# A change to a kernel

A Trainium2 kernel in raw Bass. Each change is traced through the code before it is run; then its result is given, and at the end why.

## The inputs

From the reference program:

~~~python
D_MODEL = 1024
BATCH = 1
SEQ = 512
DEPTH = 2
N_MIXERS = 2
N_META = 16
EXPAND = 2
E_POOL = EXPAND * D_MODEL
POOL_WINDOWS = (2, 4, 8, 16)
N_POOL_GROUPS = len(POOL_WINDOWS)
POOL_GROUP_DIM = E_POOL // N_POOL_GROUPS
E_HGRN = EXPAND * D_MODEL
HGRN_HEAD_DIM = 128
N_HGRN_HEADS = E_HGRN // HGRN_HEAD_DIM
CHUNK = 64
PAD_FRONT = (-N_META) % CHUNK
N_POOL_LAYERS = (DEPTH + 1) // 2
N_HGRN_LAYERS = DEPTH // 2
EPS = 1e-6
DEPTH_2 = 1
MLA_HEADS = 8
MLA_Q_RANK = 384
MLA_KV_RANK = 256
MLA_NOPE_DIM = 64
MLA_ROPE_DIM = 32
MLA_V_DIM = 64
MLA_QK_DIM = MLA_NOPE_DIM + MLA_ROPE_DIM
FOX_HEADS = 8
FOX_HEAD_DIM = 64
FOX_WIDTH = FOX_HEADS * FOX_HEAD_DIM
MIX_WIDTH = MLA_HEADS * MLA_V_DIM + FOX_WIDTH
ROPE_THETA = 10000.0
BLOCK_Q = 128
IN_SPLITS = (MLA_Q_RANK, MLA_KV_RANK, MLA_ROPE_DIM, FOX_WIDTH, FOX_WIDTH, FOX_WIDTH, FOX_HEADS)
IN_WIDTH = sum(IN_SPLITS)
PEER_HEADS = 8
N_KEYS = 128
N_EXPERTS = N_KEYS * N_KEYS
PEER_QDIM = 256
PEER_HALF = PEER_QDIM // 2
def setup_inputs(seed=0):
    out = dict(first_inputs(seed))
    for name, value in second_inputs(seed + 1).items():
        if name != "x":
            out[name + "_2"] = value
    return out
def setup_inputs(seed=0):
    import zlib
    import numpy as np
    out = dict(_drawn_inputs(seed))
    spreads = {}
    factors = {'b_ada_2': 5.865,
     'norm1_g_2': 8.0,
     'mla_qa_g_2': 8.0,
     'mla_kva_g_2': 8.0,
     'mla_q_g_2': 8.0,
     'mla_k_g_2': 8.0,
     'fox_q_g_2': 8.0,
     'fox_k_g_2': 8.0,
     'norm2_g_2': 6.728}
    for name, (base, spread) in spreads.items():
        noise = np.random.default_rng([zlib.crc32(name.encode()), seed]).standard_normal(out[name].shape)
        drawn = base * np.exp(spread * noise) if base else spread * noise
        out[name] = __import__('jax').numpy.asarray(drawn.astype(out[name].dtype))
    for name, factor in factors.items():
        out[name] = (out[name] * factor).astype(out[name].dtype)
    return out
~~~

## The kernel

This version passes the check below. Parts that the changes do not touch are left out, as marked.

~~~python
from contextlib import ExitStack
import numpy as np
import concourse.bass as bass
from concourse import mybir
ALU = mybir.AluOpType
ACT = mybir.ActivationFunctionType
F32 = mybir.dt.float32
F32R = mybir.dt.float32r
BF16 = mybir.dt.bfloat16
I32 = mybir.dt.int32
U32 = mybir.dt.uint32
AX_X = mybir.AxisListType.X
ds = bass.ds
P = 128
D = 1024
KC = D // P
SEQ = 512
META = 16
T = META + SEQ
HALF = T // 2
TT = SEQ // P
# ... lines 22 to 27 left out
HEADS = 16
LEVELS = (1, 2, 4, 8, 16, 32, 64)
CHUNKS = [(0, META)] + [(META + P * j, P) for j in range(TT)]
AH = 8
Q_RANK, KV_RANK, NOPE, ROPE, VD = 384, 256, 64, 32, 64
QK = NOPE + ROPE
# ... lines 34 to 43 left out
TOPK = 16
GRP = 2
GT = 64
ROWS = [("norm_w", 16), ("pool_scale", 16), ("hgrn_o_norm", 16), ("hgrn_lb_logits", 32), ("final_norm_w", 8),
        ("norm1_g_2", 8), ("norm2_g_2", 8), ("mla_qa_g_2", 3), ("mla_kva_g_2", 2), ("c_2", 8)]
COL, _n = {}, 0
for _name, _rows in ROWS:
    COL[_name] = _n
# ... lines 52 to 54 left out
class Chain:
    def __init__(self, eng, sem):
        self.eng, self.sem, self.n, self.base = eng, sem, 0, 0
    def link(self, ins):
        ins.then_inc(self.sem, 1)
        self.n += 1
        self.eng.wait_ge(self.sem, self.base + self.n)
    def enter(self, turn, per_turn):
        self.before, self.per_turn = self.base + self.n, per_turn
        self.base, self.n = turn * per_turn + self.before, 0
    def leave(self, turns):
        assert self.n == self.per_turn, (self.sem, self.n)
# ... lines 67 to 72 left out
class Phase:
    def __init__(self, nc, name):
        self.nc, self.name, self.ctx = nc, name, ExitStack()
# ... lines 76 to 80 left out
    def sb(self, name, shape, dt=F32):
        return self.ctx.enter_context(self.nc.sbuf_tensor(f"{self.name}_{name}", shape, dt))
    def ps(self, name, shape, dt=F32):
        return self.ctx.enter_context(self.nc.psum_tensor(f"{self.name}_{name}", shape, dt))
    def sem(self, name):
        sem = self.nc.alloc_semaphore(name=f"{self.name}_{name}")
        used_semaphores.append(sem)
        return sem
# ... lines 89 to 91 left out
class Norm:
    def __init__(self, keep, ph, x, out, gain, tokens, total, sums, rs, shift=None, parts=None,
                 spans=None):
        self.keep, self.x, self.out, self.gain, self.tokens, self.total = keep, x, out, gain, tokens, total
        self.sums, self.shift, self.parts, self.spans = sums, shift, parts, spans or [(0, tokens)]
        self.rs, self.warm = rs, ph.sb("n_warm", [P, 1])
        self.summed, self.rooted, self.own, self.scaled, self.ready, self.low = (
            ph.sem(s) for s in ("n_summed", "n_rooted", "n_own", "n_scaled", "n_ready", "n_low"))
    def pe(self, pe):
        half = self.tokens // 2
        for h in range(2):
            last = pe.matmul(self.sums[:, h, 0:half], self.keep["ones"][:, :], self.total[:, h * half:(h + 1) * half],
                             start=True, stop=True)
        last.then_inc(self.summed, 1)
    def act(self, act):
        act.activation(self.warm[:, :], self.keep["eps"][:, 0:1], ACT.Sqrt)
        act.wait_ge(self.summed, 1)
        act.activation(self.rs[:, :].rearrange("p (h t) -> p h t", h=2), self.sums[:, :, 0:self.tokens // 2], ACT.Sqrt,
                       bias=self.keep["eps"][:, 0:1], scale=1.0 / D).then_inc(self.rooted, 1)
        self.shifts(act, 0)
    def shifts(self, act, span):
        a, b = self.spans[span]
        for c in range(KC):
            act.wait_ge(self.scaled, span * KC + c + 1)
            if self.shift is not None:
                act.activation(self.out[:, c, a:b], self.out[:, c, a:b], ACT.Identity, bias=self.shift(c))\
                   .then_inc(self.ready, 1)
            else:
                act.activation(self.parts[0][:, c], self.out[:, c, :], ACT.Copy).then_inc(self.ready, 1)
    def dve(self, dve, span):
        a, b = self.spans[span]
        dve.wait_ge(self.rooted, 1)
        dve.reciprocal(self.rs[:, a:b], self.rs[:, a:b]).then_inc(self.own, 1)
        dve.wait_ge(self.own, span + 1)
        for c in range(KC):
            dve.scalar_tensor_tensor(out=self.out[:, c, a:b], in0=self.x[:, c, a:b], scalar=self.gain(c),
                                     in1=self.rs[:, a:b], op0=ALU.mult, op1=ALU.mult).then_inc(self.scaled, 1)
    def pool(self, pool):
        if self.parts:
            for c in range(KC):
                pool.wait_ge(self.ready, c + 1)
# ... lines 133 to 187 stand in the diff
    turns = D // P
    nsp = len(spans)
    tokens = spans[-1][0] + spans[-1][1]
    ak = KC // 2
    by_dve = kc * 5 // 8
    nt = len(totals)
    with Phase(nc, name) as ph:
        once = begun and "rl" in begun
        w = [None if early else ph.sb("w0", [P, kc, P])[:, :, :], ph.sb("w1", [P, kc, P])[:, :, :]]
        done = begun["rows"] if begun else 0
        wh = [begun["wh"] if begun and not once else ph.sb("wh0", [P, kc, P], F32R)[:, :, :],
              ph.sb("wh1", [P, kc, P], F32R)[:, :, :]]
        wl = [begun["wl"] if begun and not once else ph.sb("wl0", [P, kc, P], F32R)[:, :, :],
              ph.sb("wl1", [P, kc, P], F32R)[:, :, :]]
        wh0, wl0 = (begun["wh"], begun["wl"]) if once else (wh[0], wl[0])
        rh = begun["rh"] if begun else ph.sb("rh", [P, kc, tokens], F32R)
        rl = begun["rl"] if once else ph.sb("rl", [P, kc, tokens], F32R)
        aw = ph.sb("aw", [P, 2, ak, ADA_COLS if ada else 1])
        acc = ph.sb("acc", [P, 2, ADA_COLS if ada else 1])
        sq = ph.sb("sq", [P, nt, tokens])
        ps = ph.ps("ps", [P, 2, nsp, 512])
        pa = ph.ps("pa", [P, 2, 512])
        w_in = [ph.sem("w_in0"), ph.sem("w_in1")]
        aw_in = [ph.sem("aw_in0"), ph.sem("aw_in1")]
        (summed, taken, wh_done, wl_done, rh_done, rl_done, rl_done2, aw_used, acc_done, a_summed, own, sq_done,
         sq_added) = (
            ph.sem(s) for s in "summed taken wh_done wl_done rh_done rl_done rl_done2 aw_used acc_done a_summed own "
                               "sq_done sq_added".split())
        if early:
            w[0], w_in[0] = early
        if once:
            w_in[0] = begun["loaded"]
        blk = ph.block()
        view = weight.rearrange("(k p) n -> p k n", p=P)
# ... lines 222 to 252 left out
        def _(pe):
            pe.sem_inc(summed, 2)
            def partitions(m, b):
                pe.wait_ge(acc_done, m + 1)
                for c in range(ADA_COLS // P):
                    last = pe.matmul(pa[:, b, c:c + 1], acc[:, b, c * P:(c + 1) * P], keep["ones"][:, 0:1],
                                     start=True, stop=True)
                last.then_inc(a_summed, 1)
            def products(b, k, j, x, y):
                for s, (at, n) in enumerate(spans):
# ... lines 263 to 265 left out
            def step(m, b, i, first):
                pe.wait_ge(taken, (m + 1) * nsp)
                if first:
                    pe.wait_ge(wh_done, 1)
                    for j, (x, y) in enumerate(((wh0, rh), (wl0, rh), (wh0, rl))):
# ... lines 271 to 282 left out
                else:
                    pe.wait_ge(wl_done, m + 3)
                    for k in range(kc):
                        for j, (x, y) in enumerate(((wh[b], rh), (wh[b], rl), (wl[b], rh))):
                            last = products(b, k, j, x, y)
                last.then_inc(summed, 1)
# ... lines 289 to 294 left out
        def _(act):
            def high(m, b, i):
                act.wait_ge(w_in[b], (i + 1) * 16)
                act.wait_ge(summed, m + 1)
                act.activation(wh[b], w[b], ACT.Copy).then_inc(wh_done, 1)
            def squares(m, b):
                for j, (gain, total) in enumerate(totals):
# ... lines 302 to 304 left out
                    act.activation(sq[:, j], target(m), ACT.Square, scale=gain(m) if gain else 1.0)\
# ... lines 306 to 339 left out
        def _(dve):
            ch = Chain(dve, own)
# ... lines 342 to 348 left out
            def add(m, b):
                dve.wait_ge(a_summed, m + 1)
                n = ADA_COLS // P
                to = keep["mod"][:, ds((m + ada[1] * turns) * n, n)]
                dve.tensor_tensor(to, pa[:, b, 0:n], to, ALU.add)
            def add_squares(m):
                for j, (gain, total) in enumerate(totals):
                    dve.wait_ge(sq_done, m * nt + (j + 1))
                    dve.wait_ge(sq_added, m * nt + (j + 1))
                    dve.tensor_tensor(total[:, :], total[:, :], sq[:, j], ALU.add).then_inc(sq_added, 1)
            def step(m, b, i, first):
# ... lines 360 to 373 left out
                dve.wait_ge(summed, m + 3)
# ... lines 375 to 380 left out
            for gain, total in totals:
                dve.memset(total[:, :], 0.0).then_inc(sq_added, 1)
# ... lines 383 to 396 left out
    at = g * 512 + m * P
# ... lines 398 to 401 left out
def pool_phase(nc, io, keep, raw, uh2, ul2, next_w):
# ... lines 403 to 407 left out
    with Phase(nc, "pool") as ph:
# ... lines 409 to 424 left out
        w_in = [ph.sem(f"w_in{b}") for b in range(STAGES)]
        (inv_in, x_in, rows_in, consts_in, cols_in) = (ph.sem(s) for s in "inv_in x_in rows_in consts_in cols_in".split())
        (turned, cols_done, x_taken, squared, sq_added, norm_summed, rooted, rs_done, shifted, exped, next_high,
         wh_done, wl_done, xh_done, xl_done, summed, v_taken, g_taken, g_ready, d_taken, pooled, uh_done, ul_done,
         uh2_done, ul2_done, own) = (
            ph.sem(s) for s in "turned cols_done x_taken squared sq_added norm_summed rooted rs_done shifted exped next_high "
# ... lines 431 to 433 left out
        both = lambda a: a.rearrange("p (h t) -> p h t", h=2)
        hT, cols, total, lb = keep["hT"], keep["cols"], keep["total"], keep["lb"]
# ... lines 436 to 449 left out
        def _(sp):
            for t in range(TT):
                sp.dma_start(x_rows(t), io["x"][0, t * P:(t + 1) * P, :]).then_inc(x_in, 16)
            for to, src in list(row_loads())[1:6]:
                sp.dma_start(to, src).then_inc(rows_in, 16)
# ... lines 455 to 457 left out
            sp.dma_start(inv[:, :, :], io["k_inv_count"].rearrange("(a g) t -> a g t", a=1)
                         .to_broadcast([P, NG, T])).then_inc(inv_in, 16)
# ... lines 460 to 479 left out
        def _(pe):
            ident = keep["ident"]
# ... lines 482 to 488 left out
            for c in range(KC):
                if c == 4:
                    pe.wait_ge(rows_in, 16 * (len(ROWS) + 2))
                    pe.transpose(ps[:, 1, 0, 0:NROWS], prows, ident[0:NROWS, 0:NROWS]).then_inc(turned, 1)
                    pe.transpose(ps[:, 0, 0, 0:48], brows, ident[0:48, 0:48]).then_inc(turned, 1)
# ... lines 494 to 503 left out
            for n, (g, part, m) in enumerate(units):
# ... lines 505 to 520 left out
                else:
# ... lines 522 to 526 left out
                    elif n == 3:
                        pe.wait_ge(rooted, 1)
# ... lines 529 to 531 left out
                last.then_inc(summed, 1)
# ... lines 533 to 540 left out
        def _(act):
            def high(n):
# ... lines 543 to 545 left out
                if n >= 2:
                    act.wait_ge(summed, n - 1)
# ... lines 548 to 551 left out
            for to, src in list(row_loads())[:1] + list(row_loads())[6:]:
                act.dma_start(to, src).then_inc(rows_in, 16)
# ... lines 554 to 557 left out
            for c in range(KC):
# ... lines 559 to 561 left out
                act.activation(xh[:, c], hT[:, c, :], ACT.Copy, scale=gain(c)).then_inc(xh_done, 1)
            high(1)
            for c in range(KC):
# ... lines 565 to 568 left out
                act.activation(sq[:, c % 2], hT[:, c, :], ACT.Square).then_inc(squared, 1)
            high(3)
            act.wait_ge(norm_summed, 1)
            act.activation(both(rs), ps[:, 3, :, 0:HALF], ACT.Sqrt, bias=keep["eps"][:, 0:1], scale=1.0 / D)\
               .then_inc(rooted, 1)
            for n, (g, part, m) in enumerate(units):
                act.wait_ge(summed, n + 1)
# ... lines 576 to 594 left out
        def _(pool):
            gains = keep["gains"]
            col = lambda a: a.rearrange("(p a) -> p a", a=1)
            for c, name, rows in ((G_Q, "mla_q_g_2", QK), (G_K, "mla_k_g_2", QK), (G_BF, "b_f_2", AH)):
                pool.dma_start(gains[0:rows, c:c + 1], col(io[name])).then_inc(cols_in, 16)
            for c, name in ((G_FQ, "fox_q_g_2"), (G_FK, "fox_k_g_2")):
                for r in (0, FD):
                    pool.dma_start(gains[r:r + FD, c:c + 1], col(io[name])).then_inc(cols_in, 16)
# ... lines 603 to 619 left out
        def _(dve):
            ch = Chain(dve, own)
            for c in range(KC):
                if c == 4:
                    dve.wait_ge(turned, 5)
                    dve.tensor_copy(cols[:, :], ps[:, 1, 0, 0:NROWS]).then_inc(cols_done, 1)
# ... lines 626 to 631 left out
                dve.tensor_copy(hT[:, c, META:T], ps[:, 2 + c % 4 // 2, c % 2, :]).then_inc(x_taken, 1)
# ... lines 633 to 652 left out
            dve.wait_ge(rooted, 1)
            dve.reciprocal(rs, rs).then_inc(rs_done, 1)
            dve.wait_ge(rs_done, 1)
            dve.wait_ge(inv_in, 16)
            for g, window in enumerate(WINDOWS):
                for m in range(GC):
                    v = vp[m % 2]
                    dve.wait_ge(summed, 12 * g + m + 1)
# ... lines 661 to 677 left out
                for m in range(GC):
                    n = 12 * g + 4 + m
                    dve.wait_ge(summed, n + 1)
# ... lines 681 to 683 left out
                for m in range(GC):
                    n = 12 * g + 8 + m
                    dve.wait_ge(summed, n + 1)
# ... lines 687 to 705 left out
def hgrn_phase(nc, io, keep, hx, whl, wo, wo_in, og, w, w_in, masks, masks_in, ahead):
# ... lines 707 to 710 left out
    F, Q, GATE, I = range(4)
    PARTS = {Q: 0, F: 1, I: 2, GATE: 3}
    with Phase(nc, "hgrn") as ph:
# ... lines 714 to 733 left out
        (wh_done, wl_done, projected, proj_taken, own, sig_done, f_done, ln_done, k_done, cum_done,
         diff_done, exp_done, kq_done, kdiff_done, eb_done, hats_done, turned, kt_done, sc0_done, sc0_taken,
         sc_done, sc_masked, sc_added, v_turned, vt_done, kv_done, states_done, o_done, sq_done, ss_done,
         root_done, head_done, passed, row_done) = (
            ph.sem(s) for s in (
# ... lines 739 to 742 left out
        norm = Norm(keep, ph, keep["hT"], og[:, HEADS - KC:HEADS, :],
# ... lines 744 to 747 left out
        both = lambda a: a.rearrange("p (h t) -> p h t", h=2)
# ... lines 749 to 791 left out
        def _(pool):
# ... lines 793 to 796 left out
            def levels(n, b, some):
                pool.wait_ge(k_done, n + 1)
                pool.wait_ge(proj_taken, n * 4 + (Q + 1))
                for l in some:
# ... lines 801 to 805 left out
                    e, to = blocks(e_[:, l % 3], d, at), blocks(kq[:, l], d, at)
# ... lines 807 to 824 left out
        def _(act):
# ... lines 826 to 830 left out
            def decays(n, b):
                for l, d in enumerate(LEVELS):
# ... lines 833 to 838 left out
                    act.activation(e[:, :, :d], x[:, :, :d], ACT.Exp, scale=-1.0).then_inc(exp_done, 1)
                act.activation(qh[:, b], b_[:, :], ACT.Exp)
                act.activation(ebe[:, b, :], b_[:, META + P - 1:META + 3 * P:P], ACT.Exp).then_inc(eb_done, 1)
                act.wait_ge(kdiff_done, n + 1)
                act.activation(kh[:, :], kh[:, :], ACT.Exp).then_inc(eb_done, 1)
            def past_o(n, o_):
# ... lines 845 to 850 left out
                act.activation(osq[:, META:], pS[:, 0, :], ACT.Square).then_inc(sq_done, 1)
            def root(n, rs):
                act.wait_ge(ss_done, n + 1)
                act.activation(rs[:, 0:META], pM[:, 0, META:2 * META], ACT.Sqrt, bias=keep["eps"][:, 0:1],
                               scale=1.0 / P)
                act.activation(rs[:, META:], pS[:, 1, :], ACT.Sqrt, bias=keep["eps"][:, 0:1],
                               scale=1.0 / P).then_inc(root_done, 1)
            def step(n, b, ahead):
# ... lines 859 to 861 left out
                if has(n, 0):
                    act.wait_ge(v_turned, n + 1)
                    act.activation(vt[:, 1:, :], pp[:, 1, 0, :].rearrange("p (j v) -> p j v", j=TT), ACT.Copy)
                    act.activation(vt[0:META, 0, :], pp[0:META, 1, 1, 0:P], ACT.Copy).then_inc(vt_done, 1)
# ... lines 866 to 907 left out
        def _(pe):
            def project(n, part, begin=0, end=KC):
# ... lines 910 to 917 left out
                for c in range(begin, end):
                    if isinstance(n, int) and n == 0 and part == F:
                        pe.wait_ge(norm.low, c + 1)
# ... lines 921 to 932 left out
            def squares(n):
                pe.wait_ge(sq_done, n + 1)
                pe.matmul(pM[:, 0, META:2 * META], keep["ones"][:, :], osq[:, 0:META], start=True, stop=True)
                pe.matmul(pS[:, 1, :], keep["ones"][:, :], osq[:, META:], start=True, stop=True).then_inc(ss_done, 1)
            def scores(n, b, l):
# ... lines 938 to 945 left out
                to = bank_of(n, l)
# ... lines 947 to 978 left out
            def mixed(n, b):
# ... lines 980 to 982 left out
                for j in range(TT):
                    t = slice(j * P, (j + 1) * P)
                    pe.matmul(pS[:, 0, t], vt[:, 1 + j, :], sm[:, t], start=True, stop=False)
                    last = pe.matmul(pS[:, 0, t], state[:, j, :], qh[:, b, META + j * P:META + (j + 1) * P],
# ... lines 987 to 1029 left out
            norm.pe(pe)
# ... lines 1031 to 1033 left out
        def _(dve):
            ch = Chain(dve, own)
            lb = keep["lb"]
            c0 = COL["hgrn_o_norm"]
# ... lines 1038 to 1044 left out
            def sums(n):
# ... lines 1046 to 1051 left out
            def difference(n, l):
# ... lines 1053 to 1057 left out
                n_b = (T - at) // (2 * d)
                dve.tensor_tensor(blocks(dif[:, l % 2], d, at), x, x[:, :, d - 1:d].to_broadcast([P, n_b, 2 * d]),
                                  ALU.subtract).then_inc(diff_done, 1)
            def to_end(n):
                if has(n, 1):
                    dve.wait_ge(turned, n)
                end = b_[:, META - 1:META]
                dve.tensor_tensor(kh[:, 0:META], end.to_broadcast([P, META]), b_[:, 0:META], ALU.subtract)
                x = b_[:, META:KT].rearrange("p (j t) -> p j t", t=P)
                dve.tensor_tensor(kh[:, META:].rearrange("p (j t) -> p j t", t=P),
                                  x[:, :, P - 1:P].to_broadcast([P, TT - 1, P]), x, ALU.subtract)\
# ... lines 1069 to 1074 left out
            def mask(n, l):
# ... lines 1076 to 1078 left out
                if l == 0:
                    dve.tensor_tensor(four(sm[:, :]), four(bank_of(n, 0)), masks[:, 0:1, :].to_broadcast([P, TT, P]),
                                      ALU.mult).then_inc(sc_masked, 1)
                    dve.wait_ge(sc_masked, n * NL + 1)
                else:
# ... lines 1084 to 1087 left out
                    dve.tensor_tensor(packed(prod[:, :]), packed(bank_of(n, l)[:, 0:SEQ // 2]),
                                      only.to_broadcast([P, TT, m, d]), ALU.mult).then_inc(sc_masked, 1)
                    dve.wait_ge(sc_masked, n * NL + (l + 1))
                    to = seconds(sm[:, :], d)
                    ch.link(dve.tensor_tensor(to, to, prod[:, :].rearrange("p (m x) -> p m x", x=d), ALU.add))
            def mask_short(n):
                dve.wait_ge(sc0_done, n + 1)
                ch.link(dve.tensor_tensor(s0m[:, :, :], pM[0:META, 1, 0:NL0 * META].rearrange("p (l t) -> p l t", l=NL0),
                                          masks[0:META, 0:NL0, 0:META], ALU.mult))
# ... lines 1097 to 1107 left out
            def scaled(n, o_=o_, rs=rs):
                dve.wait_ge(root_done, n + 1)
                ch.link(dve.reciprocal(rs[:, :], rs[:, :]))
                ch.link(dve.scalar_tensor_tensor(out=rs[:, :], in0=o_[:, :], scalar=keep["cols"][:, ds(n + c0, 1)],
# ... lines 1112 to 1114 left out
            def step(n, b, ahead):
# ... lines 1116 to 1122 left out
                if ahead >= 1:
                    sums(n + 1)
# ... lines 1125 to 1134 left out
                    if kind == "m" and has(n, 0):
                        mask(n, int(l))
                if has(n, 0):
                    dve.sem_inc(sc_added, 1)
                    states(n, b)
                if has(n, 1):
                    scaled(n - 1)
                if ahead >= 1:
                    hats(n + 1, 1 - b)
            dve.sem_inc(head_done, 1)
            norm.dve(dve, 0)
            def last_step(n, b):
                dve.wait_ge(o_done, n)
                mask(n, 0)
                mask(n, 1)
                mask_short(n)
                for l in range(2, NL):
                    mask(n, l)
                dve.sem_inc(sc_added, 1)
                states(n, b)
                scaled(n - 1)
            walk(dve, lambda n, b, ahead: step(n, b, ahead) if ahead else last_step(n, b), ch, 13)
            scaled(HEADS - 1, last_o, last_rs)
def latent_phase(nc, io, keep, hm, la, oT, w, wl, w_in, wl_in, weighted, ahead):
    n_lat = (Q_RANK + KV_RANK) // P
    with Phase(nc, "latent") as ph:
        z, ex, lf, fc = (ph.sb(s, [AH, SEQ]) for s in ("z", "ex", "lf", "fc"))
        ones_row = ph.sb("ones_row", [AH, SEQ])
        pos_i = ph.sb("pos_i", [QK, SEQ], I32)
        ang, turns, red = (ph.sb(s, [QK, SEQ]) for s in ("ang", "turns", "red"))
        inv_freq = ph.sb("inv_freq", [QK, 1])
# ... lines 1166 to 1172 stand in the diff
        @blk.sync
        def _(sp):
            ahead(sp)
            sp.dma_start(pos_i[:, :], io["positions_2"].to_broadcast([QK, SEQ])).then_inc(k_in, 16)
            sp.dma_start(inv_freq[:, :], io["k_inv_freq"]).then_inc(k_in, 16)
            sp.dma_start(la["rot"][:, :], io["k_rot"]).then_inc(k_in, 16)
            sp.dma_start(la["pair"][:, :], io["k_pair"]).then_inc(k_in, 16)
            sp.dma_start(la["causal"][:, :], io["k_causal"]).then_inc(k_in, 16)
            sp.dma_start(la["sel"][:, :], io["k_sel"]).then_inc(k_in, 16)
        @blk.tensor
        def _(pe):
            norm.pe(pe)
            for kind, m in tiles:
                rows = {"f": AH, "k": QK, "l": P}[kind]
                pe.wait_ge(wl_in if kind == "f" else w_in, 16)
                for k in range(KC):
                    if kind == "f":
                        pe.wait_ge(norm.ready, k + 1)
                    lhs = wl[:, k, :] if kind == "f" else \
                        w[:, k, FQ_AT - QK:FQ_AT] if kind == "k" else w[:, k, m * P:(m + 1) * P]
                    last = pe.matmul(pr[0:rows, m, :], lhs, hm[:, k, :], start=k == 0, stop=k == KC - 1)
                last.then_inc(summed, 1)
        @blk.scalar
        def _(act):
            norm.act(act)
            for i, (kind, m) in enumerate(tiles):
                if kind == "f":
                    continue
                act.wait_ge(summed, i + 1)
                if kind == "k":
                    act.activation(la["kpe"][NOPE:QK, :], pr[NOPE:QK, m, :], ACT.Copy)
# ... lines 1204 to 1207 left out
                act.activation(la["lat"][:, m, :], pr[:, m, :], ACT.Copy)
                act.activation(oT[:, m, :], pr[:, m, :], ACT.Square)
                if m == 4:
                    act.wait_ge(z_done, 2)
                    act.activation(ex[:, :], ex[:, :], ACT.Exp, scale=-1.0).then_inc(ex_done, 1)
                    act.wait_ge(ex_done, 1)
                    act.activation(ex[:, :], ex[:, :], ACT.Ln, bias=1.0).then_inc(ln_done, 1)
        @blk.vector
        def _(dve):
            ch = Chain(dve, own)
            L, F = la["left"], la["right"]
            norm.dve(dve)
# ... lines 1220 to 1226 left out
            ch.link(dve.tensor_scalar(gains[0:QK, G_Q:G_Q + 1], gains[0:QK, G_Q:G_Q + 1], float(QK) ** -0.5, None, ALU.mult))
            ch.link(dve.tensor_scalar(gains[:, G_FQ:G_FQ + 1], gains[:, G_FQ:G_FQ + 1], float(FD) ** -0.5, None, ALU.mult))
            dve.wait_ge(summed, 1)
            ch.link(dve.tensor_scalar(z[:, :], pr[0:AH, 6, :], gains[0:AH, G_BF:G_BF + 1], None, ALU.add))
# ... lines 1231 to 1249 left out
            norm.residual(dve)
# ... lines 1251 to 1257 left out
def attention_phase(nc, io, keep, la, hm, oT, wm, wkv, wf, wm_in, wf_in):
    with Phase(nc, "attn") as ph:
        U, N = 2 * TT, AH
        mla = [p % 2 == 1 for p in range(N)]
        raw, sq = ph.sb("raw", [P, 4, SEQ]), ph.sb("sq", [P, 4, SEQ])
        rs, rsq = ph.sb("rs", [P, 2, SEQ]), ph.sb("rsq", [P, 2, TT])
        fraw, fsq, frs = (ph.sb(s, [P, 2, SEQ]) for s in ("fraw", "fsq", "frs"))
        turn, cos = ph.sb("turn", [P, 2, QK]), ph.sb("cos", [P, 2, SEQ])
        qk, fq, fk = ph.sb("qk", [P, 4, SEQ]), ph.sb("fq", [P, 2, SEQ]), ph.sb("fk", [P, 2, SEQ])
        ident, causal = ph.sb("ident", [P, P], F32R), ph.sb("causal", [P, P], F32R)
        tmp = ph.sb("tmp", [P, SEQ])
        v = ph.sb("v", [P, 2, TT, P])
        pr_, pT = ph.sb("p", [P, 3, SEQ]), ph.sb("pT", [P, 2, SEQ])
        nm, sums = ph.sb("nm", [P, U]), ph.sb("sums", [P, U])
        pr = ph.ps("pr", [P, 3, 512])
# ... lines 1273 to 1275 left out
        (filled, a_taken, v_taken, squared, fsquared, fnrm_done, qk_done, own, s_done, nm_done, e_done, p_done,
         t_done, pt_done, o_taken, right_done, pv_done, kpe_done, cos_done, gain_done, lat_summed, lat_rooted, lat_done, consts_done) = (
            ph.sem(s) for s in ("filled a_taken v_taken squared fsquared fnrm_done qk_done own s_done nm_done e_done "
# ... lines 1279 to 1281 left out
        gains, cols = keep["gains"], keep["cols"]
# ... lines 1283 to 1285 left out
        M_SLOTS = [[("raw", 0), ("raw", 2)], [("raw", 1), ("raw", 3), ("rot", 0)], [("ones", r) for r in order],
                   [("v", 0)], [("rot", 2)], [], [("rot", 1)], [("rot", 3)]]
        M_DVE = [[], [("rot", 0)], [], [("norm", 0), ("norm", 1), ("norm", 2)], [("rot", 2)], [("norm", 3)], [("rot", 1)],
                 [("rot", 3)]]
        F_SLOTS = [[("raw", 0)], [("raw", 1)], [("ones", 0), ("ones", 1)], [("v", 0)], [("v", 1)], [("v", 2)], [("v", 3)], []]
# ... lines 1291 to 1294 left out
        place = {e: g for g, e in enumerate(seq)}
        by_act = {e: i for i, e in enumerate(e for e in seq if e[1] != "rot")}
        by_dve = {e: i for i, e in enumerate(e for e in seq if e[1] == "rot")}
# ... lines 1298 to 1301 left out
        def bank(e):
            return pr[:, place[e] % 3, :]
# ... lines 1304 to 1309 left out
        def _(sp):
            for p in range(2, N):
# ... lines 1312 to 1318 left out
                else:
                    sp.wait_ge(filled, place[p - 2, "v", 0] + 1)
                    view = io["w_in_2"].rearrange("(k p) n -> p k n", p=P)
                    for m, at in enumerate((FQ_AT, FK_AT, FV_AT)):
                        sp.dma_start(wf[:, m], view[:, :, at + i * P:at + (i + 1) * P]).then_inc(wf_in, 16)
        @blk.tensor
        def _(pe):
            def fill(e):
# ... lines 1327 to 1329 left out
                to = bank(e)
                if g >= 3 and (kind != "v" or r == 0):
                    pe.wait_ge(*taken(seq[g - 3]))
                if mla[p] and kind == "raw":
# ... lines 1334 to 1338 left out
                    for c in range(n_k):
                        lhs = wm[:, c, r * QK:(r + 1) * QK] if r < 2 else wkv[:, c, (r - 2) * P:(r - 2) * P + NOPE]
                        last = pe.matmul(to[0:m, :], lhs, la["lat"][:, c if r < 2 else 3 + c, :],
                                         start=c == 0, stop=c == n_k - 1)
                elif kind == "raw":
                    if r == 0:
                        pe.wait_ge(wf_in, (i + 1) * 48)
                    for c in range(KC):
                        last = pe.matmul(to, wf[:, r, c, :], hm[:, c, :], start=c == 0, stop=c == KC - 1)
# ... lines 1348 to 1435 left out
        def _(pool):
            for p in range(N):
                i = p // 2
                if not mla[p]:
                    for r in range(2):
                        pool.wait_ge(*taken((p, "raw", r)))
                        if i:
                            pool.wait_ge(filled, place[p - 2, "ones", r] + 1)
                        pool.tensor_tensor(fsq[:, r, :], fraw[:, r, :], fraw[:, r, :], ALU.mult).then_inc(fsquared, 1)
                    continue
                for r in order:
                    pool.wait_ge(*taken((p, "raw", r)))
                    if i:
                        pool.wait_ge(filled, place[p - 2, "ones", r] + 1)
# ... lines 1450 to 1455 left out
        def _(act):
            def take(e):
# ... lines 1458 to 1478 left out
                else:
                    ins = act.activation(rs[0:QK, r - 2, :], src[0:QK, :], ACT.Sqrt, bias=keep["eps"][0:QK, 0:1],
                                         scale=1.0 / QK)
# ... lines 1482 to 1486 left out
            def exps(g):
# ... lines 1488 to 1490 left out
                scale = rsq[:, u // TT, g % TT:g % TT + 1] if mla[g // U] else 1.0
# ... lines 1492 to 1494 left out
                act.activation(pr_[:, g % 3, 0:n], pS[:, g % 3, 0:n], ACT.Exp, bias=nm[:, u:u + 1], scale=scale,
                               accum_out=sums[:, u:u + 1]).then_inc(e_done, 1)
# ... lines 1497 to 1519 left out
            for i, g in enumerate((G_Q, G_K)):
                gain = gains[0:QK, g:g + 1]
                act.activation(turn[0:QK, i, :], la["rot"][:, :], ACT.Copy, scale=gain).then_inc(gain_done, 1)
                act.activation(cos[0:QK, i, :], la["cos"][:, :], ACT.Copy, scale=gain).then_inc(gain_done, 1)
# ... lines 1524 to 1527 left out
        def _(dve):
            ch = Chain(dve, own)
            def entries(p, slot):
                i = p // 2
                for kind, r in (M_DVE if mla[p] else F_DVE)[slot]:
# ... lines 1533 to 1537 left out
                    elif kind == "norm" and mla[p]:
                        dve.wait_ge(*taken((p, "ones", r)))
                        root = rsq[:, r, :] if r < 2 else rs[0:QK, r - 2, :]
                        ch.link(dve.reciprocal(root, root))
                    elif kind in ("low", "high"):
                        dve.wait_ge(*taken((p, "ones", r)))
# ... lines 1544 to 1560 left out
            def largest(g):
# ... lines 1562 to 1564 left out
                to = nm[:, u:u + 1]
# ... lines 1566 to 1571 left out
            def scaled(g):
# ... lines 1573 to 1589 left out
            dve.tensor_copy(ident[:, :], keep["ident"][:, :]).then_inc(consts_done, 1)
# ... lines 1591 to 1599 left out
def peer_phase(nc, io, keep, h2, out, w, w_in, load):
# ... lines 1601 to 1605 left out
    UNITS = TT * PH
    AHEAD = 2
    with Phase(nc, "peer") as ph:
# ... lines 1609 to 1617 left out
        at = ph.sb("at", [P, 2, TOPK], U32)
# ... lines 1619 to 1622 left out
        ex, total = ph.sb("ex", [P, UNITS, TOPK]), ph.sb("total", [P, UNITS])
# ... lines 1624 to 1631 left out
        py = ph.ps("py", [P, D])
# ... lines 1633 to 1635 left out
        uv_in = [ph.sem(f"uv_in{b}") for b in range(DEPTH)]
        (k_in, sk_in, projected, q_taken, scored, c_taken, searched, own, hit_in, hit_out, idx_done, top_done, ex_done,
         h_turned, dotted, gelu_done, w_done, diag_done, v_used, v_added, x_turned, x_taken, scaled, y_taken,
         stored0, stored1) = (
            ph.sem(s) for s in "k_in sk_in projected q_taken scored c_taken searched own hit_in hit_out idx_done top_done ex_done "
# ... lines 1641 to 1643 left out
        norm = Norm(keep, ph, keep["xT"], h2,
# ... lines 1645 to 1652 left out
        xT, mod, ident = keep["xT"], keep["mod"], keep["ident"]
# ... lines 1654 to 1697 left out
        def _(dve):
            low = -3.0e38
            noted = [0]
            def note(ins):
                ins.then_inc(own, 1)
                noted[0] += 1
            def need():
                dve.wait_ge(own, noted[0])
            def route(r, piece):
# ... lines 1707 to 1756 left out
                elif piece == 10:
                    need()
                    where = atf[:, :, :].rearrange("p j (a k) -> p j a k", a=1).to_broadcast([P, 2, TOPK, TOPK])
                    dve.tensor_tensor(hit[:, r % 2], where,
                                      place[:, :, :].rearrange("p (j a) k -> p j a k", j=1)
                                      .to_broadcast([P, 2, TOPK, TOPK]), ALU.is_equal).then_inc(hit_in, 1)
# ... lines 1763 to 1799 left out
            def add(n):
# ... lines 1801 to 1804 left out
                if n % (PH * TOPK) == SHARE - 1:
                    if n >= SHARE:
                        dve.wait_ge(scaled, 2 * (s // PH))
# ... lines 1808 to 1812 left out
            def store(t):
# ... lines 1814 to 1818 left out
                dve.tensor_tensor(rows[:, t % 2, :], py[:, :], running[:, :], ALU.add).then_inc(scaled, 1)
                dve.wait_ge(scaled, 2 * t + 1)
                dve.tensor_tensor(rows[:, t % 2, :], rows[:, t % 2, :], g2[:, :], ALU.mult).then_inc(scaled, 1)
                dve.wait_ge(scaled, 2 * t + 2)
# ... lines 1823 to 1855 left out
        def _(act):
# ... lines 1857 to 1869 left out
            def exps(r):
                act.wait_ge(top_done, r + 1)
                act.activation(ex[:, r, :], top[:, r % 2, :], ACT.Exp, bias=ntop[:, r % 2, :],
                               accum_out=total[:, r:r + 1]).then_inc(ex_done, 1)
# ... lines 1874 to 1919 left out
        def _(pe):
# ... lines 1921 to 1928 left out
            def project(n, j, span):
# ... lines 1930 to 1935 left out
                for half in range(2) if j is None else (j,):
                    to = pQ[:, half * P:(half + 1) * P] if j is None else pQ[:, a:b]
                    for c in range(KC):
                        if i == 0 and half == 0:
                            pe.wait_ge(norm.ready, c + 1)
                        if i == 2:
                            pe.wait_ge(norm.ready, KC + c + 1)
# ... lines 1943 to 2033 left out
def program(nc, io, out, debug=None, stop=99):
    with Phase(nc, "keep") as ph:
        keep = {
            "ident": ph.sb("ident", [P, P]), "ones": ph.sb("ones", [P, P]), "eps": ph.sb("eps", [P, 1]),
            "gains": ph.sb("gains", [P, 5]), "cols": ph.sb("cols", [P, NROWS]), "mod": ph.sb("mod", [P, 48]),
            "lb": ph.sb("lb", [P, 2, EC]), "silu_c": ph.sb("silu_c", [P, KC]), "xT": ph.sb("xT", [P, KC, SEQ]), "total": ph.sb("total", [P, T]),
        }
        nc_keep[0] = keep
        cols = keep["cols"]
        def col(name, at=0):
            return lambda c: cols[:, COL[name] + at + c:COL[name] + at + c + 1]
        def show(name, ap):
            if debug and name in debug:
                with Phase(nc, "show_" + name) as q:
                    shown = q.sem("shown")
# ... lines 2049 to 2053 left out
        xT, mod = keep["xT"], keep["mod"]
        with Phase(nc, "first") as ph0:
            hT = keep["hT"] = ph0.sb("hT", [P, KC, T])
# ... lines 2057 to 2060 left out
            total, weighted = keep["total"], ph0.sb("weighted", [P, T])
            def rows(m):
                return hT[:, ds(m, 1), :].rearrange("p a t -> p (a t)")
            with Phase(nc, "p1") as ph1:
# ... lines 2065 to 2069 left out
                begun = {"rows": EC, "rh": uh2, "rl": ul2, "wh": first_w[0], "wl": first_w[1],
                         "loaded": ph1.sem("w0_in"), "source": view[:, :, 0:P]}
# ... lines 2072 to 2078 left out
            with Phase(nc, "p2") as ph2:
                og = ph2.sb("og", [P, HEADS, T])
                wo, wo_in = ph2.sb("wo", [P, EC, P]), ph2.sem("wo_in")
                hx, whl = ph2.sb("hx", [P, 2 * KC, T], F32R), ph2.sb("whl", [P, 2, EC, P], F32R)
                with Phase(nc, "p2n") as ph2n:
                    w, masks = ph2n.sb("w", [P, 2, KC, P]), ph2n.sb("masks", [P, 1 + len(LEVELS), P])
                    w_in, masks_in = [ph2n.sem("w_in0"), ph2n.sem("w_in1")], ph2n.sem("masks_in")
# ... lines 2086 to 2103 left out
            with Phase(nc, "p3") as ph3:
                hm = ph3.sb("hm", [P, KC, SEQ])
# ... lines 2106 to 2110 left out
                wo2, wo2_in = ph3.sb("wo2", [P, KC, P]), ph3.sem("wo2_in")
                with Phase(nc, "p3a") as ph3a:
                    wm, wkv = ph3a.sb("wm", [P, 3, 2 * QK]), ph3a.sb("wkv", [P, 2, 4 * FD])
                    wf = ph3a.sb("wf", [P, 3, KC, P])
                    wm_in, wf_in = ph3a.sem("wm_in"), ph3a.sem("wf_in")
                    with Phase(nc, "p3l") as ph3l:
                        w, wl = ph3l.sb("w", [P, KC, FQ_AT]), ph3l.sb("wl", [P, KC, AH])
                        w_in, wl_in = ph3l.sem("w_in"), ph3l.sem("wl_in")
# ... lines 2119 to 2144 left out
        with Phase(nc, "p4") as ph4:
            h2 = ph4.sb("h2", [P, KC, SEQ])
            w = ph4.sb("w", [P, 2, KC, 2 * P])
            w_in = [ph4.sem("w_in0"), ph4.sem("w_in1")]
# ... lines 2149 to 2167 left out
~~~

## The check

Each version is built for the chip and then run in the instruction-level simulator with its race detector on. The run must end, and the outputs must be finite and agree with the reference within bounds. A version can fail by a data race, a semaphore race, a deadlock, NaN or inf, wrong values, a read of memory that it has not written, or a refusal by the build. The simulator fills memory that was never written with NaN and refuses most reads of bytes that still belong to an earlier tile.

## Change 1, to the kernel above

~~~diff
--- before.py
+++ after.py
@@ -133,55 +133,67 @@
                 pool.tensor_tensor(self.parts[1][:, c], self.out[:, c, :], self.parts[0][:, c].bitcast(F32), ALU.subtract)\
                     .then_inc(self.low, 1)
 class NormPair:
-    def __init__(self, keep, ph, h, x, out, total, weighted, sums):
-        self.keep, self.h, self.x, self.out, self.total, self.weighted, self.sums = keep, h, x, out, total, weighted, sums
-        self.ra, self.rb, self.rab = (ph.sb(s, [P, SEQ]) for s in ("n_ra", "n_rb", "n_rab"))
+    def __init__(self, keep, ph, h, x, out, total, weighted, sums, rab, ra):
+        self.keep, self.h, self.x, self.out, self.total, self.weighted = keep, h, x, out, total, weighted
+        self.sums, self.rab, self.ra = sums, rab, ra
+        self.roots = ph.sb("n_roots", [P, 3, TT])
         self.gains, self.warm = ph.sb("n_gains", [P, KC]), ph.sb("n_warm", [P, 1])
-        self.summed, self.rooted, self.own, self.scaled, self.ready = (
-            ph.sem(s) for s in ("n_summed", "n_rooted", "n_own", "n_scaled", "n_ready"))
+        self.summed, self.rooted, self.own, self.scaled, self.ready, self.spread_done = (
+            ph.sem(s) for s in ("n_summed", "n_rooted", "n_own", "n_scaled", "n_ready", "n_spread"))
         at = COL["final_norm_w"]
         self.weight = keep["cols"][:, at:at + KC]
     def pe(self, pe):
-        for j, t in enumerate((self.total, self.weighted)):
-            pe.matmul(self.sums[:, j, :], self.keep["ones"][:, :], t[:, META:T], start=True, stop=True)\
-              .then_inc(self.summed, 1)
+        for i, t in enumerate((self.total, self.weighted)):
+            for j in range(TT):
+                last = pe.matmul(self.sums[:, i * TT + j:i * TT + j + 1], t[:, META + j * P:META + (j + 1) * P],
+                                 self.keep["ones"][:, 0:1], start=True, stop=True)
+            last.then_inc(self.summed, 1)
+        for i, to in ((2, self.rab), (0, self.ra)):
+            pe.wait_ge(self.scaled, 2)
+            for j in range(TT):
+                last = pe.matmul(to[:, j * P:(j + 1) * P], self.roots[:, i, j:j + 1].to_broadcast([P, P]),
+                                 self.keep["ident"][:, :], start=True, stop=True)
+            last.then_inc(self.spread_done, 1)
     def act(self, act):
         keep = self.keep
         act.activation(self.warm[:, :], keep["eps"][:, 0:1], ACT.Sqrt)
         act.wait_ge(self.summed, 1)
-        act.activation(self.ra[:, :], self.sums[:, 0, :], ACT.Sqrt, bias=keep["eps"][:, 0:1], scale=1.0 / D)\
+        act.activation(self.roots[:, 0], self.sums[:, 0:TT], ACT.Sqrt, bias=keep["eps"][:, 0:1], scale=1.0 / D)\
            .then_inc(self.rooted, 1)
         act.wait_ge(self.scaled, 1)
-        act.activation(self.rb[:, :], self.rb[:, :], ACT.Sqrt, bias=keep["eps"][:, 0:1], scale=1.0 / D)\
+        act.activation(self.roots[:, 1], self.roots[:, 1], ACT.Sqrt, bias=keep["eps"][:, 0:1], scale=1.0 / D)\
            .then_inc(self.rooted, 1)
         for c in range(KC):
-            act.wait_ge(self.scaled, c + 2)
+            act.wait_ge(self.scaled, c + 3)
             act.activation(self.out[:, c, :], self.out[:, c, :], ACT.Identity, bias=keep["mod"][:, c:c + 1])\
                .then_inc(self.ready, 1)
     def dve(self, dve):
-        keep = self.keep
+        keep, roots = self.keep, self.roots
         ch = Chain(dve, self.own)
+        at = COL["norm1_g_2"]
         for s, name in ((1, "norm1_g_2"), (4, "norm2_g_2")):
             g = keep["cols"][:, COL[name]:COL[name] + KC]
             ch.link(dve.scalar_tensor_tensor(out=g, in0=keep["mod"][:, s * KC:(s + 1) * KC], scalar=1.0, in1=g,
                                              op0=ALU.add, op1=ALU.mult))
-        at = COL["norm1_g_2"]
-        ch.link(dve.tensor_tensor(self.gains[:, :], self.weight, keep["cols"][:, at:at + KC], ALU.mult))
+            if s == 1:
+                ch.link(dve.tensor_tensor(self.gains[:, :], self.weight, keep["cols"][:, at:at + KC], ALU.mult))
         dve.wait_ge(self.rooted, 1)
-        ch.link(dve.reciprocal(self.ra[:, :], self.ra[:, :]))
+        ch.link(dve.reciprocal(roots[:, 0], roots[:, 0]))
         dve.wait_ge(self.summed, 2)
-        ch.link(dve.tensor_tensor(self.rb[:, :], self.ra[:, :], self.sums[:, 1, :], ALU.mult))
-        dve.tensor_tensor(self.rb[:, :], self.rb[:, :], self.ra[:, :], ALU.mult).then_inc(self.scaled, 1)
+        ch.link(dve.tensor_tensor(roots[:, 1], roots[:, 0], self.sums[:, TT:2 * TT], ALU.mult))
+        dve.tensor_tensor(roots[:, 1], roots[:, 1], roots[:, 0], ALU.mult).then_inc(self.scaled, 1)
         dve.wait_ge(self.rooted, 2)
-        ch.link(dve.reciprocal(self.rb[:, :], self.rb[:, :]))
-        ch.link(dve.tensor_tensor(self.rab[:, :], self.ra[:, :], self.rb[:, :], ALU.mult))
+        ch.link(dve.reciprocal(roots[:, 1], roots[:, 1]))
+        dve.tensor_tensor(roots[:, 2], roots[:, 0], roots[:, 1], ALU.mult).then_inc(self.scaled, 1)
+        dve.wait_ge(self.spread_done, 1)
         for c in range(KC):
             dve.scalar_tensor_tensor(out=self.out[:, c, :], in0=self.h[:, c, :], scalar=self.gains[:, c:c + 1],
-                                     in1=self.rab[:, :], op0=ALU.mult, op1=ALU.mult).then_inc(self.scaled, 1)
+                                     in1=self.rab, op0=ALU.mult, op1=ALU.mult).then_inc(self.scaled, 1)
     def residual(self, dve):
+        dve.wait_ge(self.spread_done, 2)
         for c in range(KC):
             dve.scalar_tensor_tensor(out=self.x[:, c, :], in0=self.h[:, c, :], scalar=self.weight[:, c:c + 1],
-                                     in1=self.ra[:, :], op0=ALU.mult, op1=ALU.mult)
+                                     in1=self.ra, op0=ALU.mult, op1=ALU.mult)
 ADA_COLS = 6 * D // 2 // KC
 def product_phase(nc, name, weight, kc, rhs, spans, finish, keep, ada=None, early=None, target=None, totals=(),
                   begun=None):
@@ -1166,7 +1178,8 @@
         pr = ph.ps("pr", [P, 8, 512])
         k_in, summed, own, z_done, ex_done, ln_done, red_done = (
             ph.sem(s) for s in "k_in summed own z_done ex_done ln_done red_done".split())
-        norm = NormPair(keep, ph, keep["hT"][:, :, META:T], keep["xT"], hm, keep["total"], weighted, pr[:, 6:8, :])
+        norm = NormPair(keep, ph, keep["hT"][:, :, META:T], keep["xT"], hm, keep["total"], weighted,
+                        pr[:, 5, :], pr[:, 0, :], pr[:, 7, :])
         blk = ph.block()
         gains = keep["gains"]
         tiles = [("f", 6), ("l", 3), ("l", 4), ("k", 5), ("l", 0), ("l", 1), ("l", 2)]
~~~

### Trace

1. The hunks, in order.
 - `NormPair.__init__`: `n_ra`, `n_rb`, `n_rab` ([P, SEQ] each) go. `n_roots` [P, 3, TT] and semaphore `spread_done` arrive. `rab` and `ra` become passed-in operands.
 - `pe`: two full-width sums become 2 x 4 one-column matmuls into `sums[:, 0:8]`, followed by two groups of four spreading matmuls into `rab` and `ra`.
 - `act`: both roots now work on [P, 4] slices. The shift waits move from `c + 2` to `c + 3`.
 - `dve`: the gains product moves into the loop, root arithmetic moves to `roots`, and a second `scaled` increment and waits on `spread_done` appear.
 - `latent_phase`: `sums` = `pr[:, 5, :]`, `rab` = `pr[:, 0, :]`, `ra` = `pr[:, 7, :]`, replacing `pr[:, 6:8, :]`.

2. Space and shapes. SBUF loses 3 x 2048 bytes per partition and gains 48, so there is no growth. `pr` is [P, 8, 512] fp32, 2 KiB per middle index, so indices 0, 5 and 7 are one PSUM bank each. `sums` takes columns 0 to 7 of bank 5; `rab` and `ra` each take 512 columns, exactly one bank. The bounds hold.

3. Is the arithmetic still right? In `pe`, `t[:, META + j*P : ...]` is stationary and `ones[:, 0:1]` is moving, so output partition m of column `i*TT + j` is the sum over features for token j*128+m. For j = 0 the tokens are 16 to 143 of `t`; for j = 3 they are 400 to 527, the end of T = 528. In the spread, lhsT[k, m] = roots[k, i, j] for every m and rhs is the identity, so out[m, n] = roots[n, i, j]: every partition receives token j*128+n. Slots 2 and 0 hold ra*rb and ra, as `n_rab` and `n_ra` did. The values match the earlier formula.

4. Are the operands legal? The broadcast stationary has dim 0 over 128 partitions and a zero step in the free dimension, a pattern along each partition. Its dtype is fp32 like `ident`. The DVE reads `self.rab` as its only PSUM tensor input; `h` and the pointer scalar are in SBUF. The Trainium skill's PSUM page allows at most one PSUM tensor input there, and that holds. `residual` is the same with `ra`. Products such as `roots[:, 0]` times `sums[:, TT:2*TT]` likewise have one PSUM input.

5. Semaphore `scaled`. Increments run 1 (slot 1 product), 2 (slot 2 product), then 3 to 10 for c = 0 to 7. ACT waits 1, then c + 3: 3, 6 at c = 3, and 10 at c = 7. PE waits 2 before each spread. All increments come from the DVE, so no count can be reached by another producer. `spread_done` goes 1 then 2, from PE alone; the DVE waits 1 before the scaling loop and 2 in `residual`. `summed` still gets exactly 2 increments, one from each group's `last`.

6. Can it deadlock? PE: sums, then wait `scaled` >= 2. DVE needs `rooted` 1, then `summed` 2, sets `scaled` 1; ACT then sets `rooted` 2; DVE sets `scaled` 2; PE spreads; DVE scales; ACT shifts; PE's `f` tile proceeds on `ready`. Nobody waits backwards. This chain closes.

7. `roots` ordering. ACT writes slot 0 and increments `rooted`; the DVE reciprocal waits 1. Slot 1 is rooted by ACT after `scaled` 1, then inverted after `rooted` 2. The inversion is linked before slot 2 is computed. PE reads slots 2 and 0 after `scaled` 2. The moved `gains` operation follows a linked write of its gain column, and is itself linked. Three links remain, so the chain count agrees.

8. Reuse of the banks by tiles. The list is f in bank 6, then l 3, l 4, k in 5, l 0, l 1, l 2. The f tile waits `norm.ready` up to 8, and `ready` 8 follows `scaled` 10, so every DVE read of `rab` in bank 0 and every read of bank 5 has ended before l 0 or k writes. Bank 7 belongs to no tile, so `residual` may read it late. PE writes bank 7 while the DVE reads bank 0, which are different banks.

9. Bank 5 during the sums. The lines are `last.then_inc(self.summed, 1)` inside the loop over i, and on ACT `act.wait_ge(self.summed, 1)` followed by a read of `self.sums[:, 0:TT]`. After group i = 0, columns 0 to 3 are complete and `summed` is 1. PE goes straight to i = 1, with no wait, and writes columns 4, 5, 6, 7 of that same bank over all four quadrants. ACT, released at 1, reads columns 0 to 3 of bank 5. Does anything hold ACT until group 1 is done? Its only other preceding instruction is the warm `Sqrt`, which depends on neither group. Does anything hold PE? Its next wait is on `scaled` after both groups. So four PE writes and one ACT read of bank 5 are unordered. The Trainium skill's PSUM page says any two engines on one bank and quadrant collide even at disjoint columns, raising an error, and that guarding must be by bank. Formerly the pair used banks 6 and 7, which kept this overlap apart.

10. The neighbouring read: the DVE's `sums[:, TT:2*TT]` follows `summed` 2 and `rooted` 1, so it is behind both PE groups and the ACT read. Each `start=True` clears written bits in bank 5, but nothing accumulates there and the data bytes stay. Only the ACT read is exposed.

11. Weighing. Values, semaphores, space and tile reuse all trace through. The single fault is step 9: an ACT read of bank 5 against PE writes to bank 5, released by an increment halfway through those writes. The order is missing on every schedule, though the touched columns differ, so a check by bytes alone would not see it. The forecast is a PSUM bank conflict reported as a data race.

Verdict before the run: it fails with a data race (chance of passing: 22 in 100).

### Result

The version failed with a data race.

~~~text
PsumBankConflict: PSUM bank conflict (core 0): Activation READ(latent_pr) and the earlier PE WRITE(latent_pr) both use PSUM bank 5, partitions 0-31, and nothing orders them: the earlier instruction is PE instruction #7606 and engine Activation is only synchronized with PE instructions through #7602.
Prior Instruction I-8561 :  PE Matmult out=[dt.float32@latent_pr_set+2567:[[4096, 128], [1, 1]]] in=[dt.float32@keep_ones_set:[[128, 128], [1, 1]], dt.float32@first_weighted_set+400:[[528, 128], [1, 128]]] start_tensor_calc=True stop_tensor_calc=True tile_size=(128, 128) tile_position=(0, 0)  update:S[latent_n_summed]++1
Current Instruction I-8647 : ACT Activation wait:S[latent_n_summed]>=1 out=[dt.float32@latent_n_roots_set:[[12, 128], [1, 4]]] in=[dt.float32@latent_pr_set+2560:[[4096, 128], [1, 4]], dt.float32@keep_eps_set:[[1, 128], [1, 1]], 0.0009765625, 0] func=ActivationFunctionType.Sqrt  update:S[latent_n_rooted]++1
~~~

## Trying a fix

Step 9 found this fault. The Activation read is ACT's root of columns 0 to 3, released by `latent_n_summed` at 1 through #7602; PE #7606 writes offset 2567, column 7 of bank 5. ACT must wait for 2, the second group's increment.

~~~diff
--- before.py
+++ after.py
@@ -158,5 +158,5 @@
         keep = self.keep
         act.activation(self.warm[:, :], keep["eps"][:, 0:1], ACT.Sqrt)
-        act.wait_ge(self.summed, 1)
+        act.wait_ge(self.summed, 2)
         act.activation(self.roots[:, 0], self.sums[:, 0:TT], ACT.Sqrt, bias=keep["eps"][:, 0:1], scale=1.0 / D)\
            .then_inc(self.rooted, 1)
~~~

Count 2 comes from the last matmul of the second group, so ACT's read follows every write of the sums to bank 5. PE reaches that increment without waiting on ACT, so no cycle forms. The DVE read stays behind `rooted`, and later tiles wait for `norm.ready`. No count or space changes. The remaining risk is a fault hidden so far, such as the zero-step stationary operand or the late read of bank 7. Chance of passing: 88 in 100.

The patched version passed the check.

The pass confirms that ACT's wait for `summed` 2 orders its read behind the sums in bank 5, and the check reported no further fault; the patched version was not run on a chip. The patch cures the fault. It gives up the overlap of ACT's first root with the second group of sums, which one bank for each group, as before the change, would keep. The column sums and the spreading stay.

## Why change 1 failed

The rule, in the message and on the Trainium skill's PSUM page, is that two engines on one bank and quadrant must be ordered, whatever the columns. Before the change, a bank for each sum made a wait for 1 enough. By the PSUM page a chip would be exposed too: an overlap raises `PSUM_COLLISION` and corrupts reads. Whether the timing overlaps there is not run.

The trace in hindsight. The forecast before the first run was right, and step 9 decided it. Its "four PE writes and one ACT read" agrees with the message, which shows the last of the four writes. Step 7's "Three links remain" holds only for the gain lines and is false as a count of the whole printed `dve`, which links six: two gain products, `self.gains`, the reciprocal of slot 0, the first slot 1 product and the reciprocal of slot 1. The fault does not depend on it. The result bears out step 11: the touched columns differ, and the check reports the conflict by bank. The first message did not reach steps 3 to 6; the pass of the patched version agrees with what they conclude on values, operands, counts and deadlock.

To carry over. When results that sat in separate PSUM banks are packed into one, check each reader released by a partial semaphore count against the producer's remaining writes to that bank, by bank and quadrant and not by column.
